# A change to a kernel

A Trainium2 kernel in raw Bass. Each change is traced through the code before it is run; then its result is given, and at the end why.

## The inputs

From the reference program:

~~~python
D_MODEL = 1024
BATCH = 1
SEQ = 256
DEPTH = 2
HEAD_DIM = 64
N_Q_HEADS = 8
N_KV_HEADS = 2
GQA_GROUP = N_Q_HEADS // N_KV_HEADS
ATTN_WIDTH = N_Q_HEADS * HEAD_DIM
KV_WIDTH = N_KV_HEADS * HEAD_DIM
N_CONV_GROUPS = 8
CONV_WIDTH = N_CONV_GROUPS * HEAD_DIM
MIX_WIDTH = ATTN_WIDTH + CONV_WIDTH
CONV_K = 3
WINDOW = 128
BLOCK = 128
D_FF = 2816
NORM_EPS = 1e-6
Q_END = ATTN_WIDTH
K_END = Q_END + KV_WIDTH
V_END = K_END + KV_WIDTH
CB_END = V_END + CONV_WIDTH
CC_END = CB_END + CONV_WIDTH
CH_END = CC_END + CONV_WIDTH
IN_WIDTH = CH_END
DEPTH_2 = 1
N_META = 16
GRID_W = 64
EPS = 1e-6
MLA_HEADS = 8
MLA_NOPE = 128
MLA_ROPE = 64
MLA_V = 128
MLA_Q_RANK = 256
MLA_KV_RANK = 256
MLA_WIDTH = MLA_HEADS * MLA_V
ROPE_BASE = 10000.0
Q_BLOCK = 128
NA_HEADS = 16
NA_HEAD_DIM = 64
NA_WIDTH = NA_HEADS * NA_HEAD_DIM
NA_WIN_R = 8
NA_WIN_C = 16
D_INNER = MLA_WIDTH + NA_WIDTH
IN_SIZES = (MLA_Q_RANK, MLA_KV_RANK, MLA_ROPE, MLA_WIDTH, NA_WIDTH, NA_WIDTH, NA_WIDTH, NA_WIDTH)
def setup_inputs(seed=0):
    out = dict(first_inputs(seed))
    for name, value in second_inputs(seed + 1).items():
        if name != "x":
            out[name + "_2"] = value
    return out
def setup_inputs(seed=0):
    import zlib
    import numpy as np
    out = dict(_drawn_inputs(seed))
    spreads = {}
    factors = {'attn_sink': 4.513,
     'norm_w_2': 6.012,
     'q_lat_norm_w_2': 8.0,
     'kv_lat_norm_w_2': 8.0,
     'mla_qn_w_2': 8.0,
     'mla_qpe_w_2': 8.0,
     'mla_kn_w_2': 8.0,
     'mla_kpe_w_2': 8.0,
     'na_q_norm_w_2': 8.0,
     'na_k_norm_w_2': 8.0,
     'na_meta_bias_2': 3.65}
    for name, (base, spread) in spreads.items():
        noise = np.random.default_rng([zlib.crc32(name.encode()), seed]).standard_normal(out[name].shape)
        drawn = base * np.exp(spread * noise) if base else spread * noise
        out[name] = jnp.asarray(drawn.astype(out[name].dtype))
    for name, factor in factors.items():
        out[name] = (out[name] * factor).astype(out[name].dtype)
    return out
~~~

## The kernel

This version passes the check below. Parts that the changes do not touch are left out, as marked.

~~~python
from contextlib import ExitStack
import numpy as np
import concourse.bass as bass
from concourse import mybir
F32 = mybir.dt.float32
F32R = mybir.dt.float32r
ACT = mybir.ActivationFunctionType
ALU = mybir.AluOpType
AX_X = mybir.AxisListType.X
P = 128
D = 1024
KT = D // P
T = 256
META = 16
TM = T + META
LAYERS = 2
FF = 2816
FT = FF // P
EPS = 1e-6
MASKED = -1e30
HEADS, HD, BLK = 8, 64, 128
QT = HEADS * HD // P
CT = 4
MH, MN, MR = 8, 128, 64
NH = 16
GW, WR, WC = 64, 4, 16
QC, KC = 32, 40
HS = TM + 48
KW = KC * WR
NW = META + KW
NK = META + T + META
EDGE = META + 16 * WR
RELR, RELC = 15, 31
SLOTS = 4
PRIME = 1
LEAD = SLOTS - 1
PT8 = 8 * P
ASIDE = {('gu1', 1): 48, ('gu1', 2): 8, ('gu2', 1): 48, ('gu2', 2): 40, ('qkv', 1): 16}
HALF = FT // 2
PTD = HALF * P
GU, DN, QKV, CONV, WOUT = 2 * FT, 2 * KT, QT + 2, 3 * CT, KT
W8_LAYER = 2 * GU + QKV + CONV + WOUT
def slot_uses(pieces, start=0):
    return [len(range((s - start) % SLOTS, pieces, SLOTS)) for s in range(SLOTS)]
class Phase:
    def __init__(self, pieces, start, before, w8, cols):
        self.pieces, self.start, self.before, self.w8, self.cols = pieces, start, before, w8, cols
    def slot(self, i):
        return (self.start + i) % SLOTS
    def uses(self, i, lap=0):
        return self.before[self.slot(i)] + i // SLOTS + 1 + lap
def plan_layer():
    phases, before, w8 = {}, [0] * SLOTS, 0
    for name, pieces, start, cols in (
        ("gu1", GU, 0, PT8), ("dn1", DN, 0, PTD), ("qkv", QKV, 0, PT8), ("conv", CONV, 0, PT8),
        ("wout", WOUT, CONV % SLOTS, PT8), ("gu2", GU, 0, PT8), ("dn2", DN, 0, PTD),
    ):
        phases[name] = Phase(pieces, start, list(before), w8, cols)
        before = [b + u for b, u in zip(before, slot_uses(pieces, start))]
        if cols == PT8:
            w8 += pieces
    return phases, before
PHASES, LAYER_USES = plan_layer()
def tile_at(phase, i):
    return ASIDE.get((phase, i), 0)
MLA_PIECES = 2 + 1 + 2 + 2 + 2 + 2 + 1 + 8
NA_PIECES = 24
FILL = 8 + 8
FILL0 = MLA_PIECES + NA_PIECES
SECOND = FILL0 + FILL + 8
def mla_outputs():
    outs, piece = [], 0
    for kinds in ([("kv", 0)], [("kv", 1)], [("kpe", 0)], [("ql", 0)], [("ql", 1)], [("gate", 0)],
                  [("uv", t) for t in range(3)], [("kn", h) for h in range(4)], [("gate", 1)],
                  [("kn", h) for h in range(4, 8)], [("gate", 2)], [("uv", 3 + t) for t in range(3)],
                  [("qn", h) for h in range(4)], [("gate", 3)], [("qn", h) for h in range(4, 8)], [("gate", 4)],
                  [("qpe", j) for j in range(MH // 2)], [("gate", 5)], [("gate", 6)], [("gate", 7)]):
        outs += [(kind, k, piece) for kind, k in kinds]
        piece += 1
    return outs
def na_outputs():
    base = MLA_PIECES
    outs = [("naq", j, base + j) for j in range(8)]
    outs += [("nak", j, base + 8 + j) for j in range(8)]
    outs += [("nav", 4 * c + f, base + 16 + 4 * c + 3) for c in range(2) for f in range(4)]
    return outs
CONV_ORDER = [(0, 0), (0, 1), (0, 2), (1, 0), (1, 1), (1, 2), (2, 0), (2, 1), (3, 0), (3, 1), (2, 2), (3, 2)]
MIX_ORDER = [0, QT, 1, QT + 1, 2, 3, QT + 2, QT + 3]
LAG = 1
# ... lines 90 to 96 stand in the diff
G_CONV = G_NORM + 8 * KT
G_SINK = G_CONV + LAYERS * CT * 3
G_HEAD = G_SINK + LAYERS * HEADS
HEAD_GAIN = {"kv": 0, "ql": 2, "kn": 4, "qn": 5, "kpe": 6, "qpe": 7, "naq": 8, "nak": 9}
SMALL = G_HEAD + 10
def build(nc, xT, metaT, w8, wd, small, mats, btab, rope, colmask, metabias, relbias, out):
    with ExitStack() as ctx:
        def sem(name):
            return ctx.enter_context(nc.semaphore(name))
        def sb(name, shape, dt=F32, stack=ctx):
            return stack.enter_context(nc.sbuf_tensor(name, shape, dt))
        x = sb("x_res", [P, KT, TM])
        raw = sb("w_raw", [P, SLOTS, PTD])
        whi = sb("w_hi", [P, SLOTS, PTD], F32R)
        wlo = sb("w_lo", [P, SLOTS, PTD], F32R)
        sb("h_hi_phase", [P, 48])
        hhi = sb("h_hi", [P, KT * HS], F32R)
        hlo = sb("h_lo", [P, KT * HS], F32R)
        sq = sb("squares", [P, 2, TM])
        h32 = sb("h_32", [P, 4, TM])
        sg = sb("silu_gate", [P, 2, T])
        g32 = sb("gated_32", [P, 2, T])
        lnv = sb("ln_mean", [P, 2, TM])
        acc = lnv[:, 1]
        rs = sb("rstd", [P, 2, TM])
        s_all = sb("scores_sb", [P, 4 * TM])
        pr_all = sb("probs", [P, 4 * TM])
        PT = sb("probs_T", [P, 4, 3 * BLK])
        S, Pr = (a[:, 0:6 * BLK].rearrange("p (s c) -> p s c", s=2) for a in (s_all, pr_all))
        S4, Pr4 = (a[:].rearrange("p (s c) -> p s c", s=4) for a in (s_all, pr_all))
        Sn = s_all[:, 0:4 * NW].rearrange("p (s c) -> p s c", s=4)
        Prn = pr_all[:, 0:8 * BLK].rearrange("p (s c) -> p s c", s=4)
        sml = sb("small_sb", [P, SMALL])
        mat = sb("mats_sb", [P, 3, P])
        ones = sb("ones_sb", [P, P])
        rop = sb("rope_sb", [P, 2, TM])
        cmask = sb("colmask_sb", [P, 2, KC])
        metab = sb("metabias_sb", [P, NH, META])
        mx = sb("row_max", [P, 2 * NH])
        nm = sb("neg_max", [P, 2 * NH])
        sums = sb("row_sums", [P, 2 * NH])
        es = sb("sink_terms", [P, 2 * HEADS])
        den = sb("denominators", [P, 2 * NH])
        rec = sb("reciprocals", [P, 2 * NH])
        vmask = sb("meta_rows", [P, 1])
        fin = sb("final_gains", [P, 2 * KT])
        ident, ones64, rot = mat[:, 0, :], mat[:, 1, :], mat[:, 2, :]
        with ExitStack() as first:
            sb("g_hi_phase", [P, 48], F32, first)
            ghi = sb("g_hi", [P, FT, T], F32R, first)
            glo = sb("g_lo", [P, FT, T], F32R, first)
            bt = sb("btab_sb", [P, HEADS, 3 * BLK], F32, first)
            q32 = sb("q_32", [P, QT, T], F32, first)
            k32 = sb("k_32", [P, T], F32, first)
            v32 = sb("v_32", [P, 2, P], F32, first)
            cc32 = sb("conv_c", [P, T], F32, first)
            u = sb("conv_u", [P, T + 2], F32, first)
            ya = sb("conv_ya", [P, 2, T], F32, first)
            yb = sb("conv_yb", [P, T], F32, first)
            yc = sb("conv_yc", [P, T], F32, first)
            m32 = sb("mix_32", [P, 2, T], F32, first)
            neg_sink = sb("neg_sink", [P, QT, 2], F32, first)
        with ExitStack() as second:
            sb("y_hi_phase", [P, 48], F32, second)
            yhi = sb("y_hi", [P, 16 * T], F32R, second)
            ylo = sb("y_lo", [P, 16 * T], F32R, second)
            k_all = sb("k_heads", [P, 8 * NK], F32, second)
            kn = k_all[:, 0:8 * TM].rearrange("p (h c) -> p h c", h=8)
            kna = k_all[:].rearrange("p (h c) -> p h c", h=8)
            qn = sb("q_heads", [P, 8, T], F32, second)
            qp = sb("q_rope", [P, MH // 2, T], F32, second)
            V = sb("v_heads", [P, 3, D], F32, second)
            kp = sb("k_rope", [P, TM], F32, second)
            sgate = sb("silu_all", [P, 8, T], F32, second)
            rel_all = sb("rel_bias", [P, 4 * NW], F32, second)
            rel = rel_all[:].rearrange("p (s c) -> p s c", s=4)
        g67, w6 = fin[:, 0:KT], fin[:, KT:2 * KT]
        wacc, wsq, w6_last = s_all[:, 0:T], s_all[:, T:2 * T], pr_all[:, 0:P]
        rs6 = rel_all[:, 0:T]
        xm = x[:, :, T:TM]
# ... lines 177 to 181 left out
        bank = [ctx.enter_context(nc.psum_tensor(f"bank{i}", [P, 512], F32)) for i in range(8)]
        SCORE, SCORES, TRANS, OUT, SUM, XSUM = 4, (4, 5), (6, 7), 1, 7, 6
# ... lines 184 to 192 left out
        acc_step, sum_done = sem("acc_step"), sem("sum_done")
# ... lines 194 to 197 left out
        x_ready = [sem(f"x_ready{p}") for p in range(2)]
# ... lines 199 to 207 left out
        cc_done, u_done, y_step = sem("cc_done"), sem("u_done"), sem("y_step")
        m_done, mix_hi, mix_lo = sem("m_done"), sem("mix_hi"), sem("mix_lo")
# ... lines 210 to 229 left out
        def uses(phase, i, layer, lap=0):
            ph = PHASES[phase]
            return layer * LAYER_USES[ph.slot(i)] + lap + (ph.uses(i) + PRIME)
        def uses0(n):
            return n + PRIME
        def uses2(i):
            return LAYERS * LAYER_USES[i % SLOTS] + i // SLOTS + (1 + PRIME)
# ... lines 237 to 250 left out
        def conv_bank(jj, kind):
            return bank[2 if (jj, kind) == (CT - 2, 2) else (2, 3, 0)[kind]][:, 0:T]
# ... lines 253 to 266 left out
        def _(sp):
            for s in raw_full:
                sp.sem_inc(s, 16 * PRIME)
# ... lines 270 to 307 left out
            def load_bias(step):
                p, b, s0 = step // 2, step % 2, 2 * (step % 2)
                if step >= 2:
                    sp.wait_ge(rel_ready, 2 * (step - 1))
                for r in range(WR):
                    t, c = r // 2, r % 2 * GW + QC * b
                    src = relbias[2 * p:2 * p + 2, c:c + QC, 2 - 2 * t:6 - 2 * t, :].rearrange("h c r k -> c h (r k)")
                    sp.dma_start(raw[r::WR, s0:s0 + 2, PT8:PT8 + T], src).then_inc(rel_loaded[b], 16)
# ... lines 316 to 330 left out
        def _(pool):
            pool.sem_inc(y_step, PRIME)
            pool.memset(ones[:], 1.0).then_inc(const_set, 1)
            pool.memset(u[:, 0:2], 0.0).then_inc(const_set, 1)
            def add_first_squares():
                for k in range(1, KT // 2):
# ... lines 337 to 341 left out
                    pool.tensor_tensor(acc[:, 0:T], first_square(0) if k == 1 else acc[:, 0:T], first_square(k), ALU.add)\
                        .then_inc(acc_step, (2, 1, KT // 2)[k - 1])
            def add_squares(q, weighted=False):
                for k in range(KT - 1):
# ... lines 346 to 353 left out
                    else:
                        pool.wait_ge(acc_step, q * 7 + k)
                        pool.tensor_tensor(acc[:, 0:T], acc[:, 0:T], sq[:, k % 2, 0:T], ALU.add)\
                            .then_inc(acc_step, 1)
                    if weighted and k:
                        pool.wait_ge(wsq_step, 2 * k)
                        pool.tensor_tensor(wacc, wacc, wsq, ALU.add).then_inc(wsq_step, 1)
            def final_gains():
# ... lines 362 to 364 left out
                pool.tensor_scalar(w6, w6, EPS, None, ALU.add).then_inc(fin_set, 1)
                pool.wait_ge(fin_set, 2)
            def meta_squares():
                pool.wait_ge(c_loaded, C_LOADS)
                pool.tensor_tensor(msq, xm, xm, ALU.mult).then_inc(msq_step, 1)
                for n, w in enumerate((4, 2, 1)):
                    pool.wait_ge(msq_step, n + 1)
                    pool.tensor_tensor(msq[:, 0:w], msq[:, 0:w], msq[:, w:2 * w], ALU.add).then_inc(msq_step, 1)
# ... lines 373 to 390 left out
            for l in range(LAYERS):
# ... lines 392 to 394 left out
                for jj in range(CT):
                    c = l * CT + jj
                    tap = [sml[:, at:at + 1] for at in range(G_CONV + 3 * c, G_CONV + 3 * c + 3)]
                    pool.wait_ge(u_done, c + (1 + PRIME))
                    if c > 1:
                        pool.wait_ge(m_done, c - 1 + PRIME)
# ... lines 401 to 403 left out
                    pool.wait_ge(y_step, c * 6 + (3 + PRIME))
                    pool.tensor_tensor(yb[:], yb[:], yc[:], ALU.add).then_inc(y_step, 1)
                    pool.wait_ge(y_step, c * 6 + (4 + PRIME))
                    pool.tensor_tensor(yj, yj, yb[:], ALU.add).then_inc(y_step, 1)
                    pool.wait_ge(y_step, c * 6 + (5 + PRIME))
# ... lines 409 to 420 left out
            for step in range(NH):
                p, b, s0 = step // 2, step % 2, 2 * (step % 2)
                two = slice(s0, s0 + 2)
# ... lines 424 to 430 left out
                for hh in range(2):
                    mask = cmask[:, b].unsqueeze(2).broadcast_to([P, KC, WR])
                    ins = pool.tensor_tensor(rel[:, s0 + hh, at:at + KW].rearrange("p (k r) -> p k r", r=WR),
                                             grid[:, hh, k0:k0 + KC], mask, ALU.add)
                    ins.then_inc(rel_ready, 1)
        @block.scalar
        def _(act):
            for s in (*hi_ready, *silu_done, pt_done):
                act.sem_inc(s, PRIME)
# ... lines 440 to 478 left out
            def gate_up(name, nxt, l, w, ahead):
                n11 = l * (2 * HALF) + w * HALF
                act.preload_act_table(ACT.Silu)
                def lap(j, last, done=0):
                    for r in range(SLOTS):
# ... lines 484 to 488 left out
                        if r % 2 == 0:
                            act.wait_ge(gate_scaled[p], count + PRIME)
                            act.activation(sg[:, p], sq[:, p, 0:T], ACT.Silu).then_inc(silu_done[p], 1)
                        else:
                            act.wait_ge(g_mul[p], count + PRIME)
                            f = j * 2 + p if not last else FT - 2 + p
                            act.activation(ghi[:, f, :], g32[:, p], ACT.Copy).then_inc(g_hi[p], 1)
# ... lines 496 to 500 left out
            def down(name, nxt, l, q):
                act.preload_act_table_set("natural_log_exp_and_others")
                act.wait_ge(sum_done, q)
                def lap(j, last):
                    for r in range(SLOTS):
                        i = r if not last else DN - SLOTS + r
                        split_ahead(name, nxt, l, i, j, last)
                        if r % 2:
                            p, o2 = r // 2, j if not last else KT // 2 - 1
                            act.wait_ge(acc_step, q * 7 + o2 * 2 + p - 1)
                            act.wait_ge(x_ready[p], q * 4 + o2 + (PRIME - 3))
# ... lines 512 to 537 left out
            def out_high(l, p):
                act.wait_ge(pv_done, l * HEADS + 2 * p + 2)
                act.activation(ghi[:, p, :], bank[OUT][:, 0:T], ACT.Copy).then_inc(mix_hi, 1)
            def mix_high(l, jj):
                act.wait_ge(m_done, l * CT + jj + (1 + PRIME))
                act.activation(ghi[:, 4 + jj, :], m32[:, jj % 2], ACT.Copy).then_inc(mix_hi, 1)
            def conv(l):
# ... lines 545 to 563 left out
                mix_high(l, CT - 2)
                mix_high(l, CT - 1)
            def wout(l, q):
                for o in range(KT):
                    if o < KT - 1:
                        split_ahead("wout", "gu2", l, o)
                    act.wait_ge(x_ready[o % 2], q * 4 + (o // 2 + PRIME - 3))
# ... lines 571 to 603 left out
            for i in range(AHEAD):
                split_ahead("gu1", "dn1", 0, i, 0, False)
            for l in range(LAYERS):
                late_rstd(l * 3)
                gate_up("gu1", "dn1", l, 0, AHEAD if l == 0 else 0)
# ... lines 609 to 726 left out
        def _(dve):
            for s in (*lo_ready, *gate_scaled, *up_scaled, *g_mul, *x_ready, cc_done, u_done, m_done):
                dve.sem_inc(s, PRIME)
# ... lines 730 to 764 left out
            def gate_up(name, nxt, l, w, q, ahead):
                n11 = l * (2 * HALF) + w * HALF
                def lap(j, last, done=0):
                    for r in range(SLOTS):
# ... lines 769 to 779 left out
                        else:
                            dve.tensor_tensor(g32[:, p], bank[2 * p + 1][:, 0:T], rs[:, 0, 0:T], ALU.mult)\
                               .then_inc(up_scaled[p], 1)
                            dve.wait_ge(silu_done[p], count + PRIME)
                            dve.wait_ge(up_scaled[p], count + PRIME)
# ... lines 785 to 789 left out
                            dve.tensor_tensor(glo[:, f, :], g32[:, p], ghi[:, f, :].bitcast(F32), ALU.subtract)\
# ... lines 791 to 796 left out
            def down(name, nxt, l, q):
                def lap(j, last):
                    for r in range(SLOTS):
                        i = r if not last else DN - SLOTS + r
                        split_ahead(name, nxt, l, i, j, last)
                        if r % 2:
                            p, o2 = r // 2, j if not last else KT // 2 - 1
                            dve.wait_ge(w_used[r], uses(name, i, l, j))
                            xo = x[:, o2 * 2 + p, 0:T]
                            dve.scalar_tensor_tensor(out=xo, in0=bank[4 + p][:, 0:T], scalar=0.5, in1=xo,
                                                     op0=ALU.mult, op1=ALU.add).then_inc(x_ready[p], 1)
                            dve.wait_ge(x_ready[p], q * 4 + o2 + (PRIME - 3))
# ... lines 809 to 827 left out
                        split_ahead("qkv", "conv", l, QKV - 3)
                    elif i == QKV - 1:
                        split_ahead("qkv", "conv", l, QKV - 2)
                        split_ahead("qkv", "conv", l, QKV - 1)
                dve.tensor_tensor(rs[:, 1, 0:T], rstd, rstd, ALU.mult).then_inc(rs2_done, 1)
            def negate_sinks(l, p):
                for hh in range(2):
                    at = G_SINK + p // QT * HEADS + hh * QT + p % QT
                    ins = dve.tensor_scalar(neg_sink[:, p % QT, hh:hh + 1], sml[:, bass.ds(l * HEADS + at, 1)], -1.0, None,
                                            ALU.mult)
                ins.then_inc(sink_set, 1)
            def neg_max_first(l, p):
                dve.wait_ge(sink_set, l * QT + p + 1)
                dve.wait_ge(sc_done, l * HEADS + 2 * p + 2)
                negate_sinks(l, p + 1)
                for hh in range(2):
                    u, h = 2 * p + hh, hh * QT + p
                    for b, cols in enumerate((slice(0, BLK), slice(BLK, 3 * BLK))):
                        ins = dve.tensor_tensor_reduce(S[:, hh, cols], bank[SCORES[hh]][:, cols], bt[:, h, cols],
                                                       -1.0, neg_sink[:, p, hh:hh + 1], ALU.add, ALU.min,
                                                       nm[:, 2 * u + b:2 * u + b + 1])
                    ins.then_inc(nm_done, 1)
            def normalise_first(l, p):
                c = 4 * p
                dve.wait_ge(exp_done, l * HEADS + 2 * p + 2)
                dve.tensor_tensor(den[:, c:c + 4], sums[:, c:c + 4], es[:, c:c + 4], ALU.add).then_inc(den_done, 1)
                dve.wait_ge(den_done, l * QT + p + 1)
                dve.reciprocal(rec[:, c:c + 4], den[:, c:c + 4]).then_inc(rec_done, 1)
                dve.wait_ge(rec_done, l * QT + p + 1)
                for hh in range(2):
                    for b, cols in enumerate((slice(0, BLK), slice(BLK, 3 * BLK))):
                        at = c + 2 * hh + b
                        ins = dve.tensor_scalar(Pr[:, hh, cols], Pr[:, hh, cols], rec[:, at:at + 1], None, ALU.mult)
                    ins.then_inc(pn_done, 1)
            def mix_low(l, n, src):
                k = MIX_ORDER[n]
                dve.wait_ge(mix_hi, l * 8 + n + 1)
                dve.tensor_tensor(glo[:, k, :], src, ghi[:, k, :].bitcast(F32), ALU.subtract).then_inc(mix_lo, 1)
            def gated(l, jj):
                i = CONV_ORDER.index((jj, 2))
                dve.wait_ge(w_used[PHASES["conv"].slot(i)], uses("conv", i, l))
                dve.wait_ge(y_step, (l * CT + jj) * 6 + (6 + PRIME))
                dve.tensor_tensor(m32[:, jj % 2], conv_bank(jj, 2), ya[:, jj % 2], ALU.mult).then_inc(m_done, 1)
            def conv(l):
                dve.wait_ge(b_loaded, 16)
                dve.wait_ge(const_set, 2)
                for i in range(CONV):
                    jj, kind = CONV_ORDER[i]
                    c = l * CT + jj
                    slot, count = PHASES["conv"].slot(i), uses("conv", i, l)
                    q, odd = divmod(i, 2)
                    if not odd and q < QT:
                        neg_max_first(l, q)
                    if not odd and 2 <= q < QT + 2:
                        mix_low(l, MIX_ORDER.index(q - 2), bank[OUT][:, 0:T])
                    if odd or q >= QT:
                        split_ahead("conv", "wout", l, i)
                    if i >= 1 and CONV_ORDER[i - 1][1] == 2:
                        gated(l, CONV_ORDER[i - 1][0])
                    if kind == 0:
                        dve.wait_ge(w_used[slot], count)
                        dve.wait_ge(rs2_done, l + 1)
                        dve.wait_ge(u_done, c + PRIME)
                        dve.tensor_tensor(cc32[:], bank[2][:, 0:T], rs[:, 1, 0:T], ALU.mult).then_inc(cc_done, 1)
                    if kind == 1:
                        dve.wait_ge(w_used[slot], count)
                        dve.wait_ge(cc_done, c + (1 + PRIME))
                        dve.wait_ge(y_step, c * 6 + (PRIME if jj == 0 else PRIME - 3))
                        dve.tensor_tensor(u[:, 2:T + 2], bank[3][:, 0:T], cc32[:], ALU.mult).then_inc(u_done, 1)
                    if not odd and q < QT:
                        normalise_first(l, q)
                    if i >= 2 and CONV_ORDER[i - 2][1] == 2:
                        jm = CONV_ORDER[i - 2][0]
                        mix_low(l, MIX_ORDER.index(QT + jm), m32[:, jm % 2])
                    if not odd and q < QT:
                        split_ahead("conv", "wout", l, i)
                mix_low(l, MIX_ORDER.index(QT + CT - 2), m32[:, (CT - 2) % 2])
                gated(l, CT - 1)
                mix_low(l, MIX_ORDER.index(QT + CT - 1), m32[:, (CT - 1) % 2])
            def wout(l, q):
# ... lines 908 to 914 stand in the diff
                        split_ahead("wout", "gu2", l, o)
                    low(q, o, o % 2)
                    if o == KT - 1:
                        split_ahead("wout", "gu2", l, o)
            dve.wait_ge(g_loaded, 16)
            for hh in range(2):
                at = G_SINK + hh * QT
                ins = dve.tensor_scalar(neg_sink[:, 0, hh:hh + 1], sml[:, at:at + 1], -1.0, None, ALU.mult)
            ins.then_inc(sink_set, 1)
            def first_low(k):
                h = slice(k * HS, k * HS + T)
                dve.wait_ge(h_hi, k + 1)
                dve.scalar_tensor_tensor(out=hlo[:, h], in0=x[:, k, 0:T], scalar=sml[:, k:k + 1],
                                         in1=hhi[:, h].bitcast(F32), op0=ALU.mult, op1=ALU.subtract).then_inc(h_lo, 1)
            def low_half(slot, half):
                at, to = half * PT8 // 2, tile_at("gu1", slot)
                if half == 0:
                    dve.wait_ge(half_hi, slot + 1)
                else:
                    dve.wait_ge(hi_ready[slot], uses0(1))
                w = slice(to + at, to + at + PT8 // 2)
                ins = dve.tensor_tensor(wlo[:, slot, w], raw[:, slot, at:at + PT8 // 2], whi[:, slot, w].bitcast(F32),
                                        ALU.subtract)
                ins.then_inc(half_lo if half == 0 else lo_ready[slot], 1)
            dve.wait_ge(x_loaded[0], 16)
            for k in range(3):
                first_low(k)
            low_half(0, 0)
            first_low(3)
            low_half(0, 1)
            dve.wait_ge(x_loaded[1], 16)
            for k in range(KT // 2, KT):
                first_low(k)
            low_half(1, 0)
            low_half(1, 1)
            split(2, PT8, uses0(1), tile_at("gu1", 2))
            for n, (a, b) in enumerate(((4, 5), (6, 7), (4, 6))):
                if n < 2:
                    dve.wait_ge(sq_done[0], a // 2 + 1)
                    dve.wait_ge(sq_done[1], a // 2 + 1)
                else:
                    dve.wait_ge(top_step, 2)
                dve.tensor_tensor(first_square(a), first_square(a), first_square(b), ALU.add).then_inc(top_step, 1)
            for i in range(AHEAD):
                split_ahead("gu1", "dn1", 0, i, 0, False)
            for l in range(LAYERS):
                gate_up("gu1", "dn1", l, 0, l * 3, AHEAD if l == 0 else 0)
                down("dn1", "qkv", l, l * 3 + 1)
                qkv(l)
                conv(l)
                wout(l, l * 3 + 2)
                gate_up("gu2", "dn2", l, 1, l * 3 + 2, 0)
                down("dn2", "gu1", l, l * 3 + 3)
            dve.wait_ge(c_loaded, C_LOADS)
            for kind, factor in (("qn", MLA_SCALE), ("qpe", MLA_SCALE), ("naq", HD ** -0.5)):
                gain = G_HEAD + HEAD_GAIN[kind]
                dve.tensor_scalar(sml[:, gain:gain + 1], sml[:, gain:gain + 1], factor, None, ALU.mult)
            dve.reduce_sum(vmask[:], ident[:, P - META:P], AX_X).then_inc(second_set, 1)
            final_norm()
            dve.wait_ge(second_set, 1)
            def split2(piece):
                if piece < SECOND:
                    split(piece % SLOTS, PT8, uses2(piece))
            def normed_dst(kind, k, c):
                if kind in latw:
                    return h32[:, c, 0:TOKENS[kind]]
                if kind in ("kpe", "qpe"):
                    return S[:, c % 2, 0:TOKENS[kind]]
                return {"kn": kn, "qn": qn}[kind][:, k, :]
            def silu(count, j, gate, taken):
                dve.wait_ge(th_done, count + 1)
                dve.scalar_tensor_tensor(out=sgate[:, j], in0=sg[:, count % 2], scalar=1.0, in1=gate,
                                         op0=ALU.add, op1=ALU.mult).then_inc(taken, 1)
            def y_product(y, o):
                if y >= 2:
                    dve.wait_ge(y_lo, y - 1)
                dst, gate = g32[:, y % 2], sgate[:, y % 8]
                if y >= 8:
                    o = o.rearrange("p (c r) -> p r c", r=WR)
                    dst, gate = (a.rearrange("p (r c) -> p r c", r=WR) for a in (dst, gate))
# ... lines 995 to 1000 left out
            def projections(outs, st):
                for n in range(len(outs) + LAG + 3):
# ... lines 1003 to 1005 left out
                    if i in st["ropes"]:
# ... lines 1007 to 1015 left out
                        dve.tensor_tensor(dst, Pr[:, 0, 0:nt], Pr[:, 1, 0:nt], ALU.add).then_inc(rope_done, 1)
# ... lines 1017 to 1112 left out
            def pair_neg_max(p):
                for t in range(2):
                    for hh in range(2):
# ... lines 1116 to 1120 left out
                        dve.tensor_tensor_reduce(Sn[:, i % 4], score_bank(t, hh, False), rel[:, i % 4], -1.0, 3.0e38,
                                                 ALU.add, ALU.min, nm[:, c:c + 1]).then_inc(nm_done, 1)
            def taken(m):
# ... lines 1124 to 1126 left out
                else:
                    dve.wait_ge(w_used[piece % SLOTS], uses2(piece))
                    dve.tensor_tensor(x[:, m - 8, 0:T], fill_out(m), x[:, m - 8, 0:T], ALU.add).then_inc(fill_taken, 1)
# ... lines 1130 to 1154 left out
            for o in range(8):
# ... lines 1156 to 1159 left out
                dve.tensor_tensor(x[:, o, 0:T], bank[o % 4][:, 0:T], x[:, o, 0:T], ALU.add)\
                   .then_inc(res_done, 1)
        @block.tensor
        def _(pe):
            for s in w_used:
                pe.sem_inc(s, PRIME)
            def product(o, slot, t, xh, xl, first, last, n=P, at=0):
                h, lo = (w[:, slot, at + t * P:at + (t + 1) * P] for w in (whi, wlo))
                pe.matmul(o, h, xh, start=first, stop=False)
                pe.matmul(o, h, xl, start=False, stop=False)
                return pe.matmul(o, lo, xh, start=False, stop=last)
            def hcols(k, n=T):
                return hhi[:, k * HS:k * HS + n], hlo[:, k * HS:k * HS + n]
            def tile8(o, slot, n=T, at=0):
                for k in range(KT):
                    mm = product(o, slot, k, *hcols(k, n), k == 0, k == KT - 1, at=at)
                mm.then_inc(w_used[slot], 1)
            def first_pair(name, ready, q):
                for k in (*range(KT - 1), KT - 1):
                    for o in (1, 0) if k == KT - 1 else (0,):
# ... lines 1180 to 1182 left out
                        mm = product(bank[o][:, 0:T], o, k, *hcols(k), k == 0, k == KT - 1, at=tile_at(name, o))
                        if k == KT - 1:
                            mm.then_inc(w_used[o], 1)
                    if k == KT - 2:
                        ready(1)
                        sum_norm(q)
                        for k1 in range(KT - 1):
                            product(bank[1][:, 0:T], 1, k1, *hcols(k1), k1 == 0, False, at=tile_at(name, 1))
# ... lines 1191 to 1212 left out
            def gate_up(name, l, w, q):
                n11 = l * (2 * HALF) + w * HALF
                def ready(r, j):
                    pe.wait_ge(lo_ready[r], uses(name, r, l, j))
                    pe.wait_ge((up_scaled if r % 2 else gate_scaled)[r // 2], n11 + (j + PRIME))
                if q == 0:
                    for r in range(2):
                        for k in range(KT):
# ... lines 1221 to 1226 left out
                            mm = product(bank[r][:, 0:T], r, k, *hcols(k), k == 0, k == KT - 1, at=tile_at(name, r))
                        mm.then_inc(w_used[r], 1)
# ... lines 1229 to 1239 left out
            def down(name, l, w, q):
                n11 = l * (2 * HALF) + w * HALF
                def lap(j):
                    for r in range(SLOTS):
                        p, half = r // 2, r % 2
                        pe.wait_ge(lo_ready[r], uses(name, r, l, j))
                        if half == 0:
                            pe.wait_ge(x_ready[p], (q * 4 - 4) + (j + PRIME))
                        pe.wait_ge(g_lo[0], n11 + (HALF + 1) // 2 if half == 0 else n11 + HALF)
                        pe.wait_ge(g_lo[1], n11 + HALF // 2 if half == 0 else n11 + HALF)
                        for k in range(HALF):
                            f = half * HALF + k
                            mm = product(bank[4 + p][:, 0:T], r, k, ghi[:, f, :], glo[:, f, :], f == 0, f == FT - 1)
                        mm.then_inc(w_used[r], 1)
                with pe.Fori(0, DN // SLOTS) as j:
                    lap(j)
            def qkv(l, q):
                first_pair("qkv", lambda i: pe.wait_ge(lo_ready[PHASES["qkv"].slot(i)], uses("qkv", i, l)), q)
                for i in range(2, QKV):
                    slot = PHASES["qkv"].slot(i)
                    pe.wait_ge(lo_ready[slot], uses("qkv", i, l))
                    if i >= 4:
                        pe.wait_ge(qkv_done, l * QKV + i - 3)
                    tile8(bank[i % 4][:, 0:T], slot)
            def scores_first(l, p):
                if p > 0:
                    pe.wait_ge(nm_done, l * HEADS + 2 * p)
                else:
                    pe.wait_ge(qkv_done, l * QKV + QKV - 1)
                for q, k in ((slice(0, BLK), slice(0, BLK)), (slice(BLK, T), slice(0, T))):
                    for hh in range(2):
                        r = slice(hh * HD, (hh + 1) * HD)
                        mm = pe.matmul(bank[SCORES[hh]][:, q.start:q.start + k.stop], q32[r, p, q], k32[r, k],
                                       start=True, stop=True)
                        if q.start:
                            mm.then_inc(sc_done, 1)
            def transposes_first(l, p):
                for hh in range(2):
                    u = 2 * p + hh
                    pe.wait_ge(pn_done, l * HEADS + u + 1)
                    if p > 0:
                        pe.wait_ge(pt_done, l * HEADS + u - 1 + PRIME)
                    for b in range(3):
                        tr = pe.transpose(bank[TRANS[hh]][:, b * BLK:(b + 1) * BLK], Pr[:, hh, b * BLK:(b + 1) * BLK], ident)
                    tr.then_inc(tr_done, 1)
            def pv_first(l, p):
                if p == 0:
                    pe.wait_ge(v_done, l + 1)
                else:
                    pe.wait_ge(mix_lo, l * 8 + MIX_ORDER.index(p - 1) + 1)
                pe.wait_ge(pt_done, l * HEADS + 2 * p + (2 + PRIME))
                for t, q, cols in ((0, slice(0, T), slice(0, T)), (1, slice(BLK, T), slice(T, 3 * BLK))):
                    for hh in range(2):
                        c = slice(hh * HD, (hh + 1) * HD)
                        mm = pe.matmul(bank[OUT][c, q], v32[:, t, c], PT[:, (2 * p + hh) % 4, cols], start=t == 0,
                                       stop=t == 1, skip_group_check=True)
                        if t == 1:
                            mm.then_inc(pv_done, 1)
            def conv(l):
                pe.wait_ge(c_loaded, C_LOADS)
                scores_first(l, 0)
                for i in range(CONV):
                    jj, kind = CONV_ORDER[i]
                    slot = PHASES["conv"].slot(i)
                    pe.wait_ge(lo_ready[slot], uses("conv", i, l))
                    if i == 0:
                        pe.wait_ge(qkv_done, l * QKV + QKV - 1)
                    if (jj, kind) == (CT - 2, 2):
                        pe.wait_ge(cc_done, l * CT + (CT + PRIME))
                    elif (jj, kind) == (CT - 1, 2):
                        pe.wait_ge(m_done, l * CT + (CT - 2 + PRIME))
                    else:
                        pe.wait_ge([cc_done, u_done, m_done][kind], l * CT + (jj + PRIME))
                    tile8(conv_bank(jj, kind), slot)
                    q = (i + 1) // 2
                    if i == 1:
                        pe.wait_ge(msq_step, 4)
                        pe.matmul(bank[OUT][:, T:TM], ones[:], msq[:, 0], start=True, stop=True)
                        pe.wait_ge(qkv_done, l * QKV + QKV)
                        for t in range(2):
                            tr = pe.transpose(bank[OUT][:, t * P:(t + 1) * P], m32[:, 0, t * P:(t + 1) * P], ident)
                        tr.then_inc(vt_done, 1)
                    if i % 2 and 2 <= q < QT + 2:
                        pv_first(l, q - 2)
                    if i % 2 and q < QT:
                        scores_first(l, q)
                    if i % 2 and q < QT + 1:
                        transposes_first(l, q - 1)
            def wout(l, q):
                for i in range(2):
# ... lines 1330 to 1349 stand in the diff
                pe.matmul(bank[SUM][:, 0:P], ones[:], ones[:], start=True, stop=True)
            for l in range(LAYERS):
                gate_up("gu1", l, 0, l * 3)
                down("dn1", l, 0, l * 3 + 1)
                qkv(l, l * 3 + 1)
                conv(l)
                wout(l, l * 3 + 2)
                gate_up("gu2", l, 1, l * 3 + 2)
                down("dn2", l, 1, l * 3 + 3)
            final_sums()
            def begin(piece):
                pe.wait_ge(lo_ready[piece % SLOTS], uses2(piece))
            def turn_values(outs, i):
                j = outs[i][1]
                pe.wait_ge(nav_copied, j + 1)
                for n, at in enumerate((0, EDGE, EDGE + P)):
                    tr = pe.transpose(bank[out_bank(outs, i)][:, n * P:(n + 1) * P], PT[:, j % 2, at:at + P], ident)
                tr.then_inc(nav_turned, 1)
            def run(outs, n, st_n0):
                kind, k, piece = outs[n]
                slot, last = piece % SLOTS, ends_piece(outs, n)
                o = bank[n % 4]
                if kind == "kv":
                    if k == 0:
                        begin(0)
                        begin(1)
                        for i in range(WARM):
                            pe.matmul(bank[2][:, 0:T], whi[:, 0, i % KT * P:(i % KT + 1) * P], ghi[:, i, :],
                                      start=True, stop=True)
                        pe.wait_ge(hm_lo_done, 1)
                        for i in range(KT):
                            pe.wait_ge(h_lo, 7 * KT + i + 1)
                            for a in range(2):
                                mm = product(bank[a][:, 0:TM], a, i, *hcols(i, TM), i == 0, i == KT - 1,
                                             at=tile_at("gu1", a))
                                if i == KT - 1:
                                    mm.then_inc(w_used[a], 1)
                    return
                if kind in ("kpe", "ql", "naq", "nak", "gate"):
                    begin(piece)
                    for i in range(KT):
                        mm = product(o[:, 0:TOKENS[kind]], slot, i, *hcols(i, TOKENS[kind]), i == 0, i == KT - 1,
                                     at=tile_at("gu1", 2) if piece == 2 else 0)
                        if kind == "gate" and i == 3:
                            sums_of(outs, ST_MLA, n - LAG)
                elif kind in ("kn", "qn", "qpe"):
                    src, wid, step = latw["kv" if kind == "kn" else "ql"]
                    if k % 4 == 0:
                        begin(piece)
                    if k == 0:
                        pe.wait_ge(h_lo, 8 * KT + (2 if kind == "kn" else 4))
                    for i in range(2):
                        c = src + i * step
                        mm = product(o[:, 0:TOKENS[kind]], slot, 2 * (k % 4) + i, yhi[:, c:c + wid],
                                     ylo[:, c:c + wid], i == 0, i == 1)
                elif kind == "uv":
                    tt = k % 3
                    if tt == 0:
                        begin(piece)
                    if k == 0:
                        pe.wait_ge(h_lo, 8 * KT + 2)
                    for i in range(2):
                        c = latw["kv"][0] + i * HS + KEYS[tt]
                        wh, wl = whi[:, slot, i * 512:(i + 1) * 512], wlo[:, slot, i * 512:(i + 1) * 512]
                        pe.matmul(o[:], yhi[:, c:c + P], wh, start=i == 0, stop=False)
                        pe.matmul(o[:], ylo[:, c:c + P], wh, start=False, stop=False)
                        mm = pe.matmul(o[:], yhi[:, c:c + P], wl, start=False, stop=i == 1)
                else:
                    f = k % 4
                    def values(kp_, ft):
                        s = (piece - 3 + kp_) % SLOTS
                        b = bank[out_bank(outs, n - f + ft)][:, 0:TM]
                        for i in range(2):
                            at = i * 512 + ft * P
                            wh, wl = whi[:, s, at:at + P], wlo[:, s, at:at + P]
                            xh, xl = hcols(2 * kp_ + i, TM)
                            pe.matmul(b, wh, xh, start=kp_ + i == 0, stop=False)
                            pe.matmul(b, wh, xl, start=False, stop=False)
                            mm = pe.matmul(b, wl, xh, start=False, stop=kp_ == 3 and i == 1)
                        return mm
                    if f == 0:
                        for kp_ in range(3):
                            begin(piece - 3 + kp_)
                            for ft in range(4):
                                if kp_ == 0 and k == 0 and ft == 3:
                                    pe.wait_ge(pj_taken, st_n0 + n - 2)
                                mm = values(kp_, ft)
                            mm.then_inc(w_used[(piece - 3 + kp_) % SLOTS], 1)
# ... lines 1438 to 1440 left out
                    mm = values(3, f)
                mm.then_inc(w_used[slot] if last else pj_done, 1)
# ... lines 1443 to 1483 left out
            def mla_transposes(step):
                for hh in range(2):
                    v = unit(0, step, hh)
                    pe.wait_ge(pn_done, U0 + v + 1)
                    if step >= 1:
                        pe.wait_ge(pt_done, U0 + v - 1 + PRIME)
# ... lines 1490 to 1492 left out
            def mla_values(step):
# ... lines 1494 to 1496 left out
                for hh in range(2):
                    v, h, at = unit(0, step, hh), 2 * p + hh, hh * T + t * P
                    pe.wait_ge(pt_done, U0 + v + (1 + PRIME))
                    for n in range(3):
                        mm = pe.matmul(bank[6 + p % 2][:, at:at + P], V[:, n, h * P:(h + 1) * P],
                                       PT[:, v % 4, n * BLK:(n + 1) * BLK], start=n == 0, stop=n == 2)
                    mm.then_inc(pv_done, 1)
# ... lines 1504 to 1529 left out
            def pair_values(p):
                if p >= 2:
                    pe.wait_ge(y_done, 8 + p - 1)
                pe.wait_ge(pt_done, NA0 + 2 * p + (2 + PRIME))
                if p == 0:
                    pe.wait_ge(pj_taken, len(MLA) + len(NA))
                for t in range(2):
                    for n, (tile, rows, _) in enumerate(value_tiles(t)):
                        for hh in range(2):
                            h = 2 * p + hh
                            mm = pe.matmul(bank[2 + p % 2][hh * HD:(hh + 1) * HD, t * P:(t + 1) * P],
                                           V[0:rows, tile, h * HD:(h + 1) * HD],
                                           PT[0:rows, 2 * t + hh, n * BLK:(n + 1) * BLK], start=n == 0, stop=n == 1)
                            if n == 1:
                                mm.then_inc(pv_done, 1)
            def fill(m, ks):
# ... lines 1546 to 1554 left out
                for k in ks:
                    xh, xl = hcols(k) if m < 8 else (yhi[:, k * T:(k + 1) * T], ylo[:, k * T:(k + 1) * T])
                    mm = product(fill_out(m), piece % SLOTS, k, xh, xl, k == 0, k == KT - 1)
                if ks[-1] == KT - 1:
                    mm.then_inc(w_used[piece % SLOTS], 1)
            def last_pair(o, k):
# ... lines 1561 to 1565 left out
                mm = product(bank[o][:, 0:T], slot, k, yhi[:, y], ylo[:, y], k == 0, k == KT - 1)
                if k == KT - 1:
                    mm.then_inc(w_used[slot], 1)
# ... lines 1569 to 1582 left out
            def y_tiles(o, slot, y0):
                for k in range(KT):
                    y = slice((y0 + k) * T, (y0 + k + 1) * T)
                    mm = product(o, slot, k, yhi[:, y], ylo[:, y], k == 0, k == KT - 1)
                mm.then_inc(w_used[slot], 1)
# ... lines 1588 to 1607 left out
    before = 0 if outs is MLA else sum(not ends_piece(MLA, i) for i in range(len(MLA)))
# ... lines 1609 to 1647 left out
def kernel(**inputs):
# ... lines 1649 to 1693 left out
    conv = a["conv_w"].reshape(LAYERS, 3, CT, P).transpose(3, 0, 2, 1).reshape(P, -1)
# ... lines 1695 to 1735 left out
~~~

## The check

Each version is built for the chip and then run in the instruction-level simulator with its race detector on. The run must end, and the outputs must be finite and agree with the reference within bounds. A version can fail by a data race, a semaphore race, a deadlock, NaN or inf, wrong values, a read of memory that it has not written, or a refusal by the build. The simulator fills memory that was never written with NaN and refuses most reads of bytes that still belong to an earlier tile.

## Change 1, to the kernel above

~~~diff
--- before.py
+++ after.py
@@ -90,7 +90,8 @@
 EARLY = 7
 WARM = 16
 PREHEAT = 24
-AHEAD = 2
+AHEAD = 3
+WOUT_BANKS = (4, 5, 6, 3)
 NORM_WIDTH = {"kv": 256, "kpe": 64, "ql": 256, "kn": 128, "qn": 128, "qpe": 64, "naq": 64, "nak": 64}
 TOKENS = {"kv": TM, "kpe": TM, "ql": T, "kn": TM, "qn": T, "qpe": T, "naq": T, "nak": TM, "gate": T}
 G_NORM = 0
@@ -908,7 +909,7 @@
                 for o in range(KT):
                     dve.wait_ge(w_used[PHASES["wout"].slot(o)], uses("wout", o, l))
                     xo = x[:, o, 0:T]
-                    dve.tensor_tensor(xo, bank[2 + o % 2][:, 0:T], xo, ALU.add).then_inc(x_ready[o % 2], 1)
+                    dve.tensor_tensor(xo, bank[WOUT_BANKS[o % 4]][:, 0:T], xo, ALU.add).then_inc(x_ready[o % 2], 1)
                     dve.wait_ge(x_ready[o % 2], q * 4 + (o // 2 + PRIME - 3))
                     scaled(q, o, o % 2)
                     if o < KT - 1:
@@ -1330,20 +1331,20 @@
                     slot = PHASES["wout"].slot(i)
                     pe.wait_ge(lo_ready[slot], uses("wout", i, l))
                 pe.wait_ge(u_done, (l + 1) * CT + PRIME)
-                pe.wait_ge(m_done, l * CT + (CT - 1 + PRIME))
                 s0, s1 = PHASES["wout"].slot(0), PHASES["wout"].slot(1)
                 for n, k in enumerate(MIX_ORDER):
                     pe.wait_ge(mix_lo, l * 8 + n + 1)
-                    a = product(bank[2][:, 0:T], s0, k, ghi[:, k, :], glo[:, k, :], n == 0, n == KT - 1)
-                    b = product(bank[3][:, 0:T], s1, k, ghi[:, k, :], glo[:, k, :], n == 0, n == KT - 1)
+                    a = product(bank[4][:, 0:T], s0, k, ghi[:, k, :], glo[:, k, :], n == 0, n == KT - 1)
+                    b = product(bank[5][:, 0:T], s1, k, ghi[:, k, :], glo[:, k, :], n == 0, n == KT - 1)
                 a.then_inc(w_used[s0], 1)
                 b.then_inc(w_used[s1], 1)
                 for o in range(2, KT):
                     slot = PHASES["wout"].slot(o)
                     pe.wait_ge(lo_ready[slot], uses("wout", o, l))
-                    pe.wait_ge(x_ready[o % 2], q * 4 + (o // 2 + PRIME - 4))
+                    if o >= 4:
+                        pe.wait_ge(x_ready[o % 2], q * 4 + (o // 2 + PRIME - 5))
                     for k in range(KT):
-                        mm = product(bank[2 + o % 2][:, 0:T], slot, k, ghi[:, k, :], glo[:, k, :], k == 0, k == KT - 1)
+                        mm = product(bank[WOUT_BANKS[o % 4]][:, 0:T], slot, k, ghi[:, k, :], glo[:, k, :], k == 0, k == KT - 1)
                     mm.then_inc(w_used[slot], 1)
             pe.wait_ge(const_set, 2)
             for _ in range(PREHEAT):
~~~

### Trace

1. The hunks, in order.
   - `AHEAD` goes from 2 to 3, and a tuple `WOUT_BANKS = (4, 5, 6, 3)` is added.
   - The DVE residual add in `wout` reads `bank[WOUT_BANKS[o % 4]]` instead of `bank[2 + o % 2]`.
   - PE `wout` drops a wait on `m_done`.
   - PE's first pair moves from banks 2, 3 to banks 4, 5.
   - Tiles 2..7 move to `WOUT_BANKS[o % 4]`. The `x_ready` wait now applies only from o = 4, with constant -5 instead of -4.

2. `AHEAD` is seen in two loops, `for i in range(AHEAD): split_ahead("gu1", "dn1", 0, i, 0, False)` on ACT and on DVE, and as the `ahead` argument of `gate_up` for l = 0. The body of `split_ahead` is left out. With `LEAD = 3`, call i should prepare piece i + 3: i = 0 piece 3 in slot 3, i = 1 piece 4 in slot 0, and the new i = 2 piece 5 in slot 1.

   Does i = 2 make a cycle? Slot 1 must be free of piece 1, which PE signals by `mm.then_inc(w_used[r], 1)` at r = 1 of the `q == 0` branch. That product needs both halves of pieces 0 and 1 and all eight h tiles. On DVE `first_low(0..7)`, `low_half(0, ·)` and `low_half(1, ·)` all stand before the `AHEAD` loop. Banks 0 and 1 need no scaled result at that time, since their counts are primed. Call i = 1 already waits for slot 0 the same way, and piece 1 adds no printed need of work queued behind the loop. Lines 1221 to 1226 are left out, so a wait hidden there cannot be checked.

3. Is piece 5 then split twice or not at all? `lap(j, last, done=0)` receives the same `ahead` on both engines, so the skip count and the early calls move together from one constant. The skipping line is left out, but three is below the four trips of r, so one lap can hold the whole skip.

4. The banks of DVE against PE in `wout`.

   | o | PE bank | DVE bank |
   |---|---|---|
   | 0, 4 | 4 | 4 |
   | 1, 5 | 5 | 5 |
   | 2, 6 | 6 | 6 |
   | 3, 7 | 3 | 3 |

   The literals `bank[4]` and `bank[5]` equal `WOUT_BANKS[0]` and `[1]`. DVE waits `w_used[...] >= uses("wout", o, l)` first, so each read follows its own product, and the increment is attached to the last matmul of the tile.

5. Reuse inside `wout`, with l = 0, q = 2, PRIME = 1. `x_ready[p]` begins at 1, and `dn1` adds 4, giving 5. The DVE add for o = 0 makes `x_ready[0]` 6, o = 2 makes it 7, o = 4 makes 8, o = 6 makes 9. The new wait at o = 4 is 8 + (2 + 1 - 5) = 6, met by the read of o = 0 in bank 4. At o = 5 it is `x_ready[1] >= 6`, the read of o = 1 in bank 5. At o = 6 it is 8 + 3 - 4 = 7, the read of o = 2 in bank 6. At o = 7 it is 7 on `x_ready[1]`, the read of o = 3 in bank 3. Each count names precisely the previous reader of that bank. For l = 1, q = 5 the base is 20 + …, and the counter has grown by twelve over the three phases since (`dn2`, `dn1` and this one's predecessor), so the same relation holds: before `wout` it stands at 17, and the o = 4 wait is 20 + 2 + 1 - 5 = 18.

6. First write to banks 4 and 5 in `wout`: can the scores still be in use? `scores_first(l, 3)` writes them at i = 5. Their readers are the `tensor_tensor_reduce` calls of `neg_max_first(l, 3)` on DVE, which copy into `S`. PE later runs `transposes_first(l, 3)` at i = 7, waiting `pn_done >= l * HEADS + 8`. That is raised by `normalise_first(l, 3)`, behind `exp_done` and behind the reduces in DVE's strict FIFO. The Trainium skill's TensorE page says matmuls start and complete in program order, so the `wout` products come after that wait. Banks 4 and 5 are closed.

7. First write to bank 6 at o = 2. `transposes_first(l, 3)` puts hh = 0 there, and the copy to `PT` raises `pt_done`. `pv_first(l, 3)` at i = 9 (q = 5) waits `pt_done >= l * HEADS + 6 + 3`, which covers all eight units of the layer. PE issues o = 2 later, so no collision remains.

8. First write to bank 3 at o = 3. Its conv use is kind 1, last (3, 1) at i = 9, read by the add into `u`, which increments `u_done`. The kept wait `u_done >= (l + 1) * CT + PRIME` needs c = l·4 + 3 finished. That closes the bank even before the first pair.

9. What did the removed `m_done >= l * CT + (CT - 1 + PRIME)` protect? Three gated products, the third being (2, 2), which `conv_bank` puts in bank 2. `wout` no longer touches bank 2. The next writer is `gu2` at r = 2; by then PE has waited `mix_lo >= l * 8 + 8`, and DVE issues `gated(l, 2)` and `gated(l, 3)` before the last `mix_low`. Bank 2, and bank 0 of (3, 2), are therefore read out. Data readiness of `ghi`/`glo` comes from the per-n `mix_lo` waits, which remain.

10. The dropped waits at o = 2, 3 leave `lo_ready` alone; that still guards the weights of slots 2 and 3. `hhi`/`hlo` are not operands of `wout`, so PE running ahead does not alter them. Accumulation groups: each tile begins with `start` in its own bank, and the Trainium skill's PSUM page states that `first_mm` clears a whole bank only on the quadrants written. The interleaved pair sits in separate banks 4 and 5, so neither clears the other.

11. Leaving `wout`: does a later writer meet a late read of 3, 4, 5 or 6? `down("dn2")` writes banks 4, 5 after `x_ready[p] >= (q * 4 - 4) + (j + PRIME)` = 9 for q = 3, meaning all four adds of each parity. Bank 3 in `gu2` needs every h tile, and `low(q, 7)` follows the o = 7 read on DVE. Bank 6 is `XSUM`; who uses it around `wout` is in left-out lines. A norm sum for this q would need the squares of tile 7, which follow the o = 6 read in DVE order. The meta sum lives in `bank[OUT]`, bank 1, untouched.

12. The riskiest new access is the write of bank 6 and the scores banks straight after attention, closed by `pt_done` in `pv_first(l, 3)` and `pn_done` in `transposes_first(l, 3)`; the reuse counts close at 6 and 7. The remaining doubt is in the unseen bodies around `AHEAD` and `XSUM`. No printed line gives a fault, so the forecast is a pass.

Verdict before the run: it passes the check (chance of passing: 86 in 100).

### Result

The version passed the check. It also gave the right result on a Trainium2 chip.

## Why change 1 passed

A near version failed with a data race:

~~~text
PsumBankConflict: PSUM bank conflict (core 0): PE WRITE(bank7) and the earlier DVE READ(bank7) both use PSUM bank 7, partitions 0-31, and nothing orders them: the earlier instruction is DVE instruction #328 and engine PE is only synchronized with DVE instructions through #327.
Prior Instruction I-3629 : DVE TensorTensor wait:S[w_used3]>=22 out=[dt.float32@x_res_set+1904:[[2176, 128], [1, 256]]] in=[dt.float32@bank7_set:[[512, 128], [1, 256]], dt.float32@x_res_set+1904:[[2176, 128], [1, 256]]] op=AluOpType.add  update:S[x_ready1]++1
[cut]
~~~

From that version to this one:

~~~diff
--- before.py
+++ after.py
@@ -92,4 +92,5 @@
 PREHEAT = 24
 AHEAD = 3
+WOUT_BANKS = (4, 5, 6, 3)
 NORM_WIDTH = {"kv": 256, "kpe": 64, "ql": 256, "kn": 128, "qn": 128, "qpe": 64, "naq": 64, "nak": 64}
 TOKENS = {"kv": TM, "kpe": TM, "ql": T, "kn": TM, "qn": T, "qpe": T, "naq": T, "nak": TM, "gate": T}
@@ -909,5 +910,5 @@
                     dve.wait_ge(w_used[PHASES["wout"].slot(o)], uses("wout", o, l))
                     xo = x[:, o, 0:T]
-                    dve.tensor_tensor(xo, bank[4 + o % 4][:, 0:T], xo, ALU.add).then_inc(x_ready[o % 2], 1)
+                    dve.tensor_tensor(xo, bank[WOUT_BANKS[o % 4]][:, 0:T], xo, ALU.add).then_inc(x_ready[o % 2], 1)
                     dve.wait_ge(x_ready[o % 2], q * 4 + (o // 2 + PRIME - 3))
                     scaled(q, o, o % 2)
@@ -1330,4 +1331,5 @@
                     slot = PHASES["wout"].slot(i)
                     pe.wait_ge(lo_ready[slot], uses("wout", i, l))
+                pe.wait_ge(u_done, (l + 1) * CT + PRIME)
                 s0, s1 = PHASES["wout"].slot(0), PHASES["wout"].slot(1)
                 for n, k in enumerate(MIX_ORDER):
@@ -1343,5 +1345,5 @@
                         pe.wait_ge(x_ready[o % 2], q * 4 + (o // 2 + PRIME - 5))
                     for k in range(KT):
-                        mm = product(bank[4 + o % 4][:, 0:T], slot, k, ghi[:, k, :], glo[:, k, :], k == 0, k == KT - 1)
+                        mm = product(bank[WOUT_BANKS[o % 4]][:, 0:T], slot, k, ghi[:, k, :], glo[:, k, :], k == 0, k == KT - 1)
                     mm.then_inc(w_used[slot], 1)
             pe.wait_ge(const_set, 2)
~~~

The riskiest place is the exit from `wout`, where the last residual adds read PSUM and PE goes straight on to `gu2`. The near version put o = 3 and 7 in bank 7, which is `SUM`. Its message names the o = 7 add of layer 0: offset 1904 is 7 × 272, and `w_used3` >= 22 is 11 + 4 + 1 + 3 + 2 + `PRIME`. PE was synchronized with DVE only through #327, and the read is #328. The PE writer is not named. It is likely `sum_norm(q)`, which `first_pair` calls at `if k == KT - 2:`, before tile 7's products; its body is left out.

Here `WOUT_BANKS = (4, 5, 6, 3)` puts that read in bank 3. The next PE write there in `gu2` comes after the first pair, which needs tile 7, and `low(q, o, o % 2)` follows the add on DVE. The waits of tile 7 are in left-out lines.

Bank 3 at entry is closed by `pe.wait_ge(u_done, (l + 1) * CT + PRIME)`, behind DVE's last kind 1 read. The deciding rule comes from the message and the PSUM skill page: two engines on one bank and quadrant must be ordered.

The trace in hindsight. Steps 5 and 8 to 11 decide it: reuse counts, entry to bank 3, exit to `gu2`. The numbers recount correctly. Step 8 misnames one line: the read of bank 3 is a multiply into `u` (`ALU.mult`), not an add, though its ordering argument stands. 

Steps 2 and 3 rest on the left-out `split_ahead` and skip lines; the pass settles those doubts. Step 11's "would need the squares of tile 7" is a guess: the near message shows PE writing bank 7 without synchronization with the o = 7 add, so if that writer is the norm sum, its issue does not cover tile 7. Bank 6's o = 6 read precedes #328, and the run passed. Step 12 ranked the entry from attention as riskiest; the near failure was at the exit.

To carry over. When a change rotates a phase's outputs over other PSUM banks, check each bank's last reader against the first write of the next phase, including small sum matmuls issued before that phase's last tile is awaited.
